# A change to a kernel

A Trainium2 kernel in Tile. Each change is traced through the code before it is run; then its result is given, and at the end why.

## The inputs

From the reference program:

~~~python
D_MODEL = 2048
BATCH = 1
SEQ = 256
DEPTH = 1
CHUNK = 64
N_META = 16
LEAD = 128
Q_BLOCK = 128
EPS = 1e-6
CONV_DIM = 512
CONV_W = 3
ML_HEADS = 4
ML_DK = 256
ML_DV = 256
ML_DIM = ML_HEADS * ML_DV
DA_HEADS = 4
DA_HD = 64
DA_VD = 2 * DA_HD
DA_DIM = DA_HEADS * DA_VD
D_FF = 5632
FFN_CONV_W = 3
N_BRANCH = 3
D_IN = 3 * CONV_DIM + 2 * ML_HEADS * ML_DK + 2 * ML_DIM + 2 * ML_HEADS + 4 * DA_HEADS * DA_HD + DA_DIM + N_BRANCH * D_MODEL
kernel_name = "hybrid_gated_conv_mlstm_diffattn_encoder"
_drawn_inputs = setup_inputs
def setup_inputs(seed: int = 0) -> dict:
    key = jax.random.key(seed)
    ks = jax.random.split(key, 24)
    nrm = lambda k, shape, s: jax.random.normal(k, shape, jnp.float32) * s
    b_if = jnp.stack([nrm(ks[5], (DEPTH, ML_HEADS), 0.1),
                      jnp.linspace(3.0, 6.0, ML_HEADS)[None, :] + nrm(ks[6], (DEPTH, ML_HEADS), 0.1)], axis=1)
    return {
        "x": nrm(ks[0], (BATCH, SEQ, D_MODEL), 1.0),
        "meta": nrm(ks[1], (N_META, D_MODEL), 1.0),
        "norm_mix": 1.0 + nrm(ks[2], (DEPTH, D_MODEL), 0.02),
        "w_in": nrm(ks[3], (DEPTH, D_MODEL, D_IN), D_MODEL ** -0.5),
        "conv_a": nrm(ks[4], (DEPTH, CONV_W, CONV_DIM), CONV_W ** -0.5),
        "b_if": b_if,
        "ml_norm": 1.0 + nrm(ks[7], (DEPTH, ML_DIM), 0.02),
        "da_lambda": nrm(ks[8], (DEPTH, 4, DA_HD), 0.1),
        "da_norm": 1.0 + nrm(ks[9], (DEPTH, DA_VD), 0.02),
        "w_br_a": nrm(ks[10], (DEPTH, CONV_DIM, D_MODEL), CONV_DIM ** -0.5),
        "w_br_m": nrm(ks[11], (DEPTH, ML_DIM, D_MODEL), ML_DIM ** -0.5),
        "w_br_d": nrm(ks[12], (DEPTH, DA_DIM, D_MODEL), DA_DIM ** -0.5),
        "w_out": nrm(ks[13], (DEPTH, D_MODEL, D_MODEL), D_MODEL ** -0.5),
        "norm_ffn": 1.0 + nrm(ks[14], (DEPTH, D_MODEL), 0.02),
        "w_up": nrm(ks[15], (DEPTH, D_MODEL, 2 * D_FF), D_MODEL ** -0.5),
        "conv_ffn": nrm(ks[16], (DEPTH, FFN_CONV_W, D_FF), FFN_CONV_W ** -0.5),
        "conv_ffn_b": nrm(ks[17], (DEPTH, D_FF), 0.02),
        "w_down": nrm(ks[18], (DEPTH, D_FF, D_MODEL), D_FF ** -0.5),
        "norm_f": 1.0 + nrm(ks[19], (D_MODEL,), 0.02),
    }
def setup_inputs(seed=0):
    import zlib
    import numpy as np
    out = dict(_drawn_inputs(seed))
    spreads = {}
    factors = {'ml_norm': 8.0, 'da_norm': 6.512, 'norm_ffn': 4.143, 'conv_ffn_b': 6.173, 'norm_f': 2.916}
    for name, (base, spread) in spreads.items():
        noise = np.random.default_rng([zlib.crc32(name.encode()), seed]).standard_normal(out[name].shape)
        drawn = base * np.exp(spread * noise) if base else spread * noise
        out[name] = __import__('jax').numpy.asarray(drawn.astype(out[name].dtype))
    for name, factor in factors.items():
        out[name] = (out[name] * factor).astype(out[name].dtype)
    return out
~~~

## The kernel

This version passes the check below. Parts that the changes do not touch are left out, as marked.

~~~python
from collections import deque
from contextlib import ExitStack
import numpy as np
import concourse.bass as bass
import concourse.tile as tile
from concourse import mybir
from concourse._compat import with_exitstack
F32 = mybir.dt.float32
F32R = mybir.dt.float32r
AF = mybir.ActivationFunctionType
ALU = mybir.AluOpType
PSUM = bass.MemoryType.PSUM
P = 128
DM = 2048
KT = DM // P
NMETA = 16
SEQ = 256
TOK = NMETA + SEQ
SKIP = NMETA - 2
TQ = TOK - SKIP
NH = 4
FF = 5632
FT = FF // P
FG = 2
FGT = FT // FG
EPS = 1e-6
NEG = -1.0e30
LAM_INIT = 0.2
BLK = 8
HOLD = 13
HEAD = 5
# ... lines 32 to 50 stand in the diff
    return off, o
COFF, CW = _const_layout()
def _constants():
    c = np.zeros((P, CW), np.float32)
    def put(name, a):
        o, n = COFF[name]
        c[: a.shape[0], o : o + n] = a
# ... lines 58 to 82 stand in the diff
    jobs = _jobs()
    out = []
    head, jobs = jobs[:HEAD], jobs[HEAD:]
    for k, n in STEPS:
        for (name, c0), _, _ in head:
            out += [(name, i, c0) for i in range(k, k + n)]
    for (name, c0), k0, K in jobs:
        out += [(name, i, c0) for i in range(k0, k0 + K)]
    return out
def _jobs():
    jobs = []
    base_d = [("w_in", COL_D + i * 128) for i in range(12)]
    w = lambda i: ("w_in", i * 128)
    ga = lambda b, ct: ("w_in", COL_D + 1536 + b * DM + ct * 128)
    for h in range(NH):
        for part in range(3):
            jobs.append((base_d[part * 4 + h], 0, KT))
    for i in range(4):
        for c in (C_AX, C_AC, C_AB):
            jobs.append((w(c + i), 0, KT))
    for ct in range(KT):
        jobs.append((ga(0, ct), 0, KT))
        jobs.append((("w_br_a", ct * 128), 0, 4))
    for h in range(NH):
        for c in (C_Q, C_K, C_V, C_O):
            for j in range(2):
                jobs.append((w(c + 2 * h + j), 0, KT))
    for ct in range(KT):
        jobs.append((ga(2, ct), 0, KT))
        jobs.append((("w_br_d", ct * 128), 0, 4))
    for ct in range(KT):
        jobs.append((ga(1, ct), 0, KT))
        jobs.append((("w_br_m", ct * 128), 0, 8))
    for ct in range(KT):
        jobs.append((("w_out", ct * 128), 0, KT))
    for g in range(FG):
        for f in range(g * FGT, (g + 1) * FGT):
            jobs.append((("w_up", f * 128), 0, KT))
            jobs.append((("w_up", FF + f * 128), 0, KT))
        for ct in range(KT):
            jobs.append((("w_down", ct * 128), g * FGT, FGT))
    return jobs
NSLAB = -(-len(_blocks()) // BLK)
class Stream:
    def __init__(self, nc, pools, src, tick, ahead, nraw):
        self.nc, self.src, self.tick = nc, src, tick
# ... lines 129 to 136 left out
    def load_to(self, i):
        while self.nload < min(i, NSLAB):
            t = self.praw.tile([P, BLK * P], F32, tag="raw", name="w_raw")
            for a in self.pieces(self.nload):
                self.nc.sync.dma_start(t[:, a], self.src[self.nload][:, a])
# ... lines 142 to 145 left out
    def split_to(self, i):
        while self.nsplit < min(i, NSLAB):
# ... lines 148 to 150 left out
            hi = self.psplit.tile([P, BLK * P], F32R, tag="hi", name="w_hi")
            lo = self.psplit.tile([P, BLK * P], F32R, tag="lo", name="w_lo")
            for a in self.pieces(s):
                self.nc.scalar.copy(hi[:, a], raw[:, a])
                self.nc.vector.tensor_tensor(lo[:, a], raw[:, a], hi.bitcast(F32)[:, a], op=ALU.subtract)
            self.part[s] = (hi, lo)
            self.nsplit += 1
            self.load_to(s + 1 + self.lead)
    def block(self):
        s, j = divmod(self.n, BLK)
        self.n += 1
        if j == 0:
            self.split_to(s + 1 + self.ahead)
            self.part.pop(s - 1, None)
            self.tick()
        hi, lo = self.part[s]
        return hi[:, j * P : (j + 1) * P], lo[:, j * P : (j + 1) * P]
@with_exitstack
def encoder_layer_kernel(ctx: ExitStack, tc, xT, wst, wif, vecs, eye, consts, outT):
    nc = tc.nc
    V, S, G, T = nc.vector, nc.scalar, nc.gpsimd, nc.tensor
    base = ctx.enter_context(tc.tile_pool(name="base", bufs=1))
    praw = ctx.enter_context(tc.tile_pool(name="praw", bufs=5))
    psplit = ctx.enter_context(tc.tile_pool(name="psplit", bufs=4))
    small = ctx.enter_context(tc.tile_pool(name="small", bufs=6))
    work = ctx.enter_context(tc.tile_pool(name="work", bufs=2))
    psum = ctx.enter_context(tc.tile_pool(name="psum", bufs=8, space=PSUM))
    def bank():
        return psum.tile([P, 512], F32, tag="ps", name="ps")
    vec = base.tile([P, VW], F32, name="vec")
    ident = base.tile([P, P], F32, name="ident")
    ones = base.tile([P, P], F32, name="ones")
    V.memset(ones, 1.0)
    nhalf = base.tile([P, 4], F32, name="nhalf")
    V.memset(nhalf, -0.5)
    warm = base.tile([P, 1], F32, name="warm")
    def vs(name, i=0, n=1):
        o = VEC[name][0] + i
# ... lines 189 to 195 stand in the diff
    def flush(all=False):
        while deferred and (all or deferred[0][0] <= now[0]):
            deferred.popleft()[1]()
# ... lines 199 to 210 stand in the diff
    done = set()
    def mark(key, g):
        yield from g
        done.add(key)
    def drain(key=None):
        while background if key is None else key not in done:
            tick()
    stream = Stream(nc, (praw, psplit), wst, tick, ahead=3, nraw=5)
    def mm3(o, xh, xl, k, c0, c1, start, stop):
        wh, wl = stream.block()
        T.matmul(o, wh, xh[:, k, c0:c1], start=start, stop=False)
        T.matmul(o, wh, xl[:, k, c0:c1], start=False, stop=False)
        T.matmul(o, wl, xh[:, k, c0:c1], start=False, stop=stop)
    def proj(K, xh, xl, ks, c0, c1, evac):
        ps = bank()
        o = ps[:, : c1 - c0]
        for i in range(K):
            mm3(o, xh, xl, ks + i, c0, c1, i == 0, i == K - 1)
        later(lambda: evac(o))
    def proj2(K, xhl, a, b, evac):
        o = bank()
        for k in range(K):
            wh, wl = stream.block()
            one = lambda: T.matmul(o, wh, xhl[:, k, :, a:b], start=(k == 0), stop=(k == K - 1))
            two = lambda: T.matmul(o[:, : b - a], wl, xhl[:, k, 0, a:b], start=False, stop=False)
            for f in ((one, two) if k < K - 1 else (two, one)):
                f()
        later(lambda: evac(o[:, : b - a], o[:, b - a :]))
    def split(hi, lo, src):
        S.copy(hi, src)
        V.tensor_tensor(lo, src, hi.bitcast(F32), op=ALU.subtract)
    def split_scaled(hi, lo, src, g):
        S.activation(hi, src, AF.Copy, scale=g)
        V.scalar_tensor_tensor(lo, src, g, hi.bitcast(F32), op0=ALU.mult, op1=ALU.subtract)
    def rstd_cols(acc, cols, out):
        ps = bank()
        n = len(cols)
        for j, (a, m) in enumerate(cols):
            T.matmul(ps[:m, j : j + 1], acc[:, a : a + m], ones[:, 0:1], start=True, stop=True)
        ms = small.tile([P, 4], F32, tag="ms", name="ms")
        V.memset(ms, 1.0)
        for j, (a, m) in enumerate(cols):
            V.tensor_scalar(ms[:m, j : j + 1], ps[:m, j : j + 1], 1.0 / DM, EPS, op0=ALU.mult, op1=ALU.add)
        G.tensor_tensor(out[:, :n], ms[:, :n], nhalf[:, :n], op=ALU.pow)
    def rstd_rows(cols, r, out):
        ps = bank()
        n = 0
        for j, (a, m) in enumerate(cols):
            dg = small.tile([P, P], F32, tag="dg", name="dg", bufs=2)
            V.tensor_scalar(dg[:m, :m], ident[:m, :m], r[:m, j : j + 1], None, op0=ALU.mult)
# ... lines 261 to 267 left out
    mixl = ExitStack()
    ymp = mstack.enter_context(tc.tile_pool(name="ymp", bufs=1))
    mix = mixl.enter_context(tc.tile_pool(name="mix", bufs=1))
    mwork = mixl.enter_context(tc.tile_pool(name="mwork", bufs=2))
    cst = mix.tile([P, CW], F32, name="cst")
    sqa = ymp.tile([P, TOK], F32, tag="y0", name="sqa")
    R = base.tile([P, TOK], F32, name="R")
# ... lines 275 to 282 left out
    def square(c, n):
        S.activation(x_sb[:, c : c + n, :], x_sb[:, c : c + n, :], AF.Square)
    nc.sync.dma_start(vec[:, :KT], vecs[:, :KT])
    load_x(S, *STEPS[0])
    load_x(S, *STEPS[1])
    S.activation(warm, ones[:, 0:1], AF.Copy, scale=ones[:, 0:1])
    for n, (c, w) in enumerate(STEPS):
# ... lines 290 to 293 left out
        for k in range(c, c + w):
            split_scaled(uh[:, k, :], ul[:, k, :], x_sb[:, k, :], vs("g_mix", k))
# ... lines 296 to 299 left out
    def square_sums():
        for n in (8, 4, 2, 1):
            dst = x_sb[:, 0:n, :] if n > 1 else sqa.unsqueeze(1)
            V.tensor_tensor(dst, x_sb[:, 0:n, :], x_sb[:, n : 2 * n, :], op=ALU.add)
    stream.lead = stream.nraw
    later(square_sums, HOLD - 4)
    later(lambda: rstd_cols(sqa, KTILES, rcol), HOLD - 2)
    later(lambda: rstd_rows(KTILES, rcol, R), HOLD - 1)
    def cc(name, rows=P, a=0, n=None):
        o, w = COFF[name]
        return cst[:rows, o + a : o + (w if n is None else a + n)]
    lamp = small.tile([P, 64], F32, tag="lamp", name="lamp", bufs=1)
    lam2 = mix.tile([P, 2], F32, name="lam2")
    nlam = mix.tile([P, 1], F32, name="nlam")
    dn = mix.tile([P, 1], F32, name="dn")
    def lam_setup():
        for j in range(2):
            V.scalar_tensor_tensor(lamp, vs("lam", 128 * j, 64), 1.0, vs("lam", 128 * j + 64, 64),
                                   op0=ALU.mult, op1=ALU.mult, accum_out=lam2[:, j : j + 1])
        S.activation(lam2, lam2, AF.Exp)
        V.tensor_tensor(nlam, lam2[:, 1:2], lam2[:, 0:1], op=ALU.subtract)
        V.tensor_scalar(nlam, nlam, LAM_INIT, None, op0=ALU.subtract)
        V.tensor_scalar(dn, vs("da_norm"), 1.0 - LAM_INIT, None, op0=ALU.mult)
    dqk = ymp.tile([P, NH, TQ + TOK], F32, tag="y0", name="dqk")
    dva = ymp.tile([P, NH, 3, P], F32, tag="y1", name="dva")
    dq = [dqk[:, h, :TQ] for h in range(NH)]
    dk = [dqk[:, h, TQ:] for h in range(NH)]
    dv = [dva[:, h] for h in range(NH)]
    ydh = mix.tile([P, NH, TQ], F32R, name="ydh")
# ... lines 329 to 354 stand in the diff
            V.tensor_tensor(vt, ps, R, op=ALU.mult)
            def g():
                put(vt, *dst)
                return
                yield
            background.appendleft(g())
        return f
    def dv_put(vt, h):
        ps = bank()
# ... lines 364 to 369 stand in the diff
        S.copy(dst[:m, 0:n], v3[:m, 0:n])
        m = DTILES[1][1]
        S.copy(dst[:m, n:w], v3[:m, n:w])
    d0 = mix.tile([P, DTILES[0][1]], F32, name="d0")
    G.memset(d0, 0.0)
    def rest(n):
        for _ in range(n):
            yield
    def diff_gen(h):
        mx = small.tile([P, 6], F32, tag="mx", name="mx")
# ... lines 380 to 386 stand in the diff
            if i < 2 and shared is None:
                shared = bank()
            for m in range(2):
# ... lines 390 to 395 stand in the diff
                V.tensor_tensor_reduce(p[:nq, :nk], ps[:nq, :nk], cc(f"dam{i}", nq), 1.0, NEG,
                                       op0=ALU.add, op1=ALU.max, accum_out=mx[:nq, c : c + 1])
                pm[i, m] = p
        V.tensor_scalar(mx, mx, -0.125, None, op0=ALU.mult)
        for i, (q0, nq, nk) in reversed(list(enumerate(QTILES))):
            for m in range(2):
                c = 2 * i + m
                p = pm[i, m]
                S.activation(p[:nq, :nk], p[:nq, :nk], AF.Exp, bias=mx[:nq, c : c + 1], scale=0.125,
                             accum_out=rs[:nq, c : c + 1])
        V.reciprocal(rs, rs)
        r3 = rs.rearrange("p (i m) -> p i m", m=2)
        V.tensor_scalar(r3[:, :, 1], r3[:, :, 1], nlam, None, op0=ALU.mult)
        for i, (q0, nq, nk) in reversed(list(enumerate(QTILES))):
            p0, p1 = (pm[i, m][:nq, :nk] for m in range(2))
            V.tensor_scalar(p0, p0, rs[:nq, 2 * i : 2 * i + 1], None, op0=ALU.mult)
            V.scalar_tensor_tensor(p0 if i else d0[:nq, :nk], p1, rs[:nq, 2 * i + 1 : 2 * i + 2], p0,
                                   op0=ALU.mult, op1=ALU.add)
        k1 = DTILES[1][0] + DTILES[1][1]
        V.memset(pm[1, 0][:, QTILES[1][2] : k1], 0.0)
        yield from rest(3)
        src = [d0, pm[1, 0], pm[2, 0]]
        pairs = [(j, i) for j in range(3) for i in (2, 1, 0) if DTILES[j][0] < QTILES[i][2]]
        ps = [bank(), bank()]
        aT = [mwork.tile([P, 3, P], F32, tag="aT", name="aT") for _ in range(2)]
        for n, (j, i) in enumerate(pairs):
            k0, m = DTILES[j]
            T.transpose(ps[n // 3][:m, n % 3 * P : n % 3 * P + P], src[i][:, k0 : k0 + m], ident)
        for b in range(2):
            m = DTILES[b][1]
            S.copy(aT[b][:m], ps[b][:m, : 3 * P].rearrange("p (j q) -> p j q", j=3))
        yield from rest(2)
        po = bank()
        for i in (2, 1, 0):
            mine = [(n, j) for n, (j, ii) in enumerate(pairs) if ii == i]
            for n, j in mine:
                m = DTILES[j][1]
                T.matmul(po[:, i * P : (i + 1) * P], aT[n // 3][:m, n % 3, :], dv[h][:m, j, :], start=(n == mine[0][0]), stop=(n == mine[-1][0]))
        os_ = mwork.tile([P, 3, P], F32, tag="sl", name="os")
        ss = small.tile([P, 8], F32, tag="ss", name="ss")
        for i in (2, 1, 0):
            S.activation(os_[:, i, :], po[:, i * P : (i + 1) * P], AF.Square, accum_out=ss[:, i : i + 1])
        V.tensor_scalar(ss[:, 4:7], ss[:, 0:3], 1.0 / P, EPS, op0=ALU.mult, op1=ALU.add)
        G.tensor_tensor(ss[:, 0:3], ss[:, 4:7], nhalf[:, 0:3], op=ALU.pow)
        for i in (2, 1, 0):
            S.activation(os_[:, i, :], po[:, i * P : (i + 1) * P], AF.Copy, scale=ss[:, i : i + 1])
        yield from rest(2)
        ps = bank()
        for i, (q0, nq, nk) in enumerate(QTILES):
# ... lines 445 to 447 left out
        ps = [bank() for _ in jobs]
        for k0, n in STEPS:
# ... lines 450 to 455 left out
    def job16(c0, c1, evac):
        proj(KT, uh, ul, 0, c0, c1, evac)
    later(lam_setup)
    parts = [part for h in range(NH) for part in (
        (SKIP, TOK, evac_scaled(dq[h], SKIP, TOK)), (0, TOK, evac_scaled(dk[h], 0, TOK)), (0, TOK, v_evac(dv_put, h)))]
    def start_heads(n):
        if n % 3 == 2:
            later(lambda h=n // 3: background.append(mark(("d", h), diff_gen(h))))
    head_jobs(parts[:HEAD], start_heads)
    for n in range(HEAD, len(parts)):
        job16(*parts[n])
        start_heads(n)
    yah = mix.tile([P, 4, TQ], F32R, tag="m0", name="yah")
    yal = mix.tile([P, 4, TQ], F32R, tag="m1", name="yal")
    NA = TQ + 2
    A0 = SKIP - 2
    for i in range(4):
        ax = mwork.tile([P, NA], F32, tag="ax", name="ax")
        pa = mwork.tile([P, NA], F32, tag="pa", name="pa")
        ya = mwork.tile([P, TQ], F32, tag="ya", name="ya")
        job16(A0, TOK, evac_scaled(ax, A0, TOK))
        def ac(ps, ax=ax, pa=pa, ya=ya, i=i):
            V.tensor_tensor(pa, ps, R[:, A0:TOK], op=ALU.mult)
            V.tensor_tensor(pa, pa, ax, op=ALU.mult)
            V.tensor_scalar(ya, pa[:, 0:TQ], vs("conv_a", i), None, op0=ALU.mult)
            for j in (1, 2):
                V.scalar_tensor_tensor(ya, pa[:, j : j + TQ], vs("conv_a", 4 * j + i), ya, op0=ALU.mult, op1=ALU.add)
        def ab(ps, ax=ax, ya=ya, i=i):
            V.tensor_tensor(ax[:, :TQ], ps, R[:, SKIP:TOK], op=ALU.mult)
            V.tensor_tensor(ya, ya, ax[:, :TQ], op=ALU.mult)
            split(yah[:, i, :], yal[:, i, :], ya)
        job16(A0, TOK, ac)
        job16(SKIP, TOK, ab)
    merged = base.tile([P, KT, TQ], F32, tag="acc", name="merged")
    def gate(ct, K, bh, bl, done):
        sg = work.tile([P, TQ], F32, tag="sg", name="sg")
        def ge(ps):
            V.tensor_tensor(sg, ps, R[:, SKIP:TOK], op=ALU.mult)
            S.activation(sg, sg, AF.Sigmoid)
        job16(SKIP, TOK, ge)
        proj(K, bh, bl, 0, 0, TQ, lambda ps: done(ct, sg, ps))
    def first(ct, sg, ps):
        V.tensor_tensor(merged[:, ct, :], ps, sg, op=ALU.mult)
    def second(ct, sg, ps):
        V.tensor_tensor(sg, ps, sg, op=ALU.mult)
        V.tensor_tensor(merged[:, ct, :], merged[:, ct, :], sg, op=ALU.add)
    for ct in range(KT):
        gate(ct, 4, yah, yal, first)
    wif_raw = mwork.tile([P, KT, 8], F32, tag="ax", name="wif_raw")
# ... lines 505 to 517 stand in the diff
            T.matmul(ps[:16, :TOK], wif2[:, k, :], uh[:, k, :], start=(k == 0), stop=False)
            T.matmul(ps[:16, :TOK], wif2[:, k, :], ul[:, k, :], start=False, stop=(k == KT - 1))
# ... lines 520 to 536 stand in the diff
        V.tensor_tensor(z2, z, z, op=ALU.mult)
        V.tensor_scalar(y, z2, 1.0 / 17, 1.0 / 15, op0=ALU.mult, op1=ALU.add)
# ... lines 539 to 635 stand in the diff
                V.tensor_tensor(so, ps, R[:, SKIP:TOK], op=ALU.mult)
# ... lines 637 to 644 stand in the diff
    drain()
    mixl.close()
    mh_stack = mstack
    mhp = mh_stack.enter_context(tc.tile_pool(name="mhp", bufs=1))
    mh = mhp.tile([P, KT, TQ], F32R, name="mh")
    ml = mhp.tile([P, KT, TQ], F32R, name="ml")
    def third(ct, sg, ps):
        second(ct, sg, ps)
        split(mh[:, ct, :], ml[:, ct, :], merged[:, ct, :])
    for ct in range(KT):
        gate(ct, 8, ym["h"], ym["l"], third)
    tick()
    h2 = base.tile([P, KT, TQ], F32, tag="acc", name="h2")
    fhl = base.tile([P, KT, 2, TQ], F32R, tag="u", name="fhl")
    fh, fl = fhl[:, :, 0, :], fhl[:, :, 1, :]
    acc = base.tile([P, TQ], F32, name="acc2")
    R2 = base.tile([P, TQ], F32, name="R2")
    rc2 = base.tile([P, 4], F32, name="rc2")
    for ct in range(KT):
        xr = mhp.tile([P, TQ], F32, tag="xr", name="xr", bufs=3)
        nc.sync.dma_start(xr, xT[:, ct, SKIP:TOK])
        def oe(ps, ct=ct, xr=xr):
            h = h2[:, ct, :]
            V.tensor_tensor(h, ps, xr, op=ALU.add)
            split_scaled(fh[:, ct, :], fl[:, ct, :], h, vs("g_ffn", ct))
            if ct == 0:
                S.activation(acc, h, AF.Square)
            else:
                sq = mhp.tile([P, TQ], F32, tag="sq2", name="sq2", bufs=2)
                S.activation(sq, h, AF.Square)
                G.tensor_tensor(acc, acc, sq, op=ALU.add)
        proj(KT, mh, ml, 0, 0, TQ, oe)
    F_TILES = [(0, 128), (128, 128), (256, 2)]
    flush(True)
    later(lambda: rstd_cols(acc, F_TILES, rc2), 1)
    later(lambda: rstd_rows(F_TILES, rc2, R2), 3)
    mstack.close()
    actp = ctx.enter_context(tc.tile_pool(name="actp", bufs=1))
    fwork = ctx.enter_context(tc.tile_pool(name="fwork", bufs=2))
    A = {}
    def up_a(f, t):
        def e(ps):
            a = fwork.tile([P, TQ], F32, tag="fa", name="fa")
            V.tensor_tensor(a, ps, R2, op=ALU.mult)
            V.tensor_scalar(t, a[:, 2:TQ], vs("conv_f", 2 * FT + f), vs("conv_fb", f), op0=ALU.mult, op1=ALU.add)
            for j in (1, 0):
                V.scalar_tensor_tensor(t, a[:, j : j + SEQ], vs("conv_f", j * FT + f), t, op0=ALU.mult, op1=ALU.add)
            S.activation(t, t, AF.Gelu)
# ... lines 693 to 704 left out
    for g in range(FG):
# ... lines 706 to 711 left out
        def down(ct, g=g):
            def e(*ps):
# ... lines 714 to 720 left out
                else:
                    sq = fwork.tile([P, SEQ], F32, tag="sq2", name="sq2")
                    S.activation(sq, h, AF.Square)
                    if ct == KT - 1:
                        last.append(sq)
                    else:
                        G.tensor_tensor(acc3, acc3, sq, op=ALU.add)
                S.activation(h, h, AF.Copy, scale=vs("g_f", ct))
# ... lines 729 to 736 left out
    ps = bank()
    for j in range(2):
        for a in (acc3, last[0]):
            T.matmul(ps[:, j : j + 1], a[:, j * P : (j + 1) * P], ones[:, 0:1], start=(a is acc3), stop=(a is not acc3))
    V.tensor_scalar(rc3[:, 2:4], ps[:, 0:2], 1.0 / DM, EPS, op0=ALU.mult, op1=ALU.add)
    G.tensor_tensor(rc3[:, 0:2], rc3[:, 2:4], nhalf[:, 0:2], op=ALU.pow)
    R3 = bank()
    for j in range(2):
        dg = small.tile([P, P], F32, tag="dg", name="dg", bufs=2)
        V.tensor_scalar(dg, ident, rc3[:, j : j + 1], None, op0=ALU.mult)
        T.matmul(R3[:, j * P : (j + 1) * P], ones, dg, start=True, stop=True)
    edges = [0, 1] + list(range(2, KT + 1, 2))
    for n, (a, b) in enumerate(zip(edges, edges[1:])):
        hv = h2[:, a:b, 2:TQ]
        V.tensor_tensor(hv, hv, R3[:, :SEQ].unsqueeze(1).broadcast_to([P, b - a, SEQ]), op=ALU.mult)
        (nc.sync, S)[n % 2].dma_start(outT[:, a:b, :], hv)
def kernel(**inputs):
    import concourse.bacc as _bacc
    import concourse.tile as _tile
    from concourse.bass_utils import run_bass_kernel_spmd as _run
    a = {k: np.asarray(v) for k, v in inputs.items()}
    f32 = np.float32
    x = np.concatenate([a["meta"], a["x"][0]], axis=0)
    xT = np.ascontiguousarray(x.T.reshape(KT, P, TOK).transpose(1, 0, 2))
    w = {"w_in": a["w_in"][0], "w_br_a": a["w_br_a"][0], "w_br_m": a["w_br_m"][0], "w_br_d": a["w_br_d"][0],
         "w_out": a["w_out"][0], "w_up": a["w_up"][0], "w_down": a["w_down"][0]}
    wst = np.zeros((NSLAB, P, BLK * P), f32)
    for b, (name, k, c0) in enumerate(_blocks()):
        s, j = divmod(b, BLK)
        wst[s, :, j * P : (j + 1) * P] = w[name][k * P : (k + 1) * P, c0 : c0 + P]
    wif = np.ascontiguousarray(w["w_in"][:, COL_IF : COL_IF + 8].reshape(KT, P, 8).transpose(1, 0, 2))
    cols = lambda v: v.reshape(-1, P).T
    conv = lambda v: np.concatenate([cols(v[j]) for j in range(3)], axis=1)
    rows = lambda v: np.broadcast_to(v.reshape(1, -1), (P, v.size))
    vecs = np.ascontiguousarray(np.concatenate([
# ... lines 772 to 778 stand in the diff
    for name, v in (("xT", xT), ("wst", wst), ("wif", wif), ("vecs", vecs), ("eye", np.eye(P, dtype=f32)), ("consts", _constants())):
        arrays[f"in_{name}"] = v
        args.append(nc.dram_tensor(f"in_{name}", v.shape, mybir.dt.from_np(v.dtype), kind="ExternalInput").ap())
    args.append(nc.dram_tensor("out_0", (P, KT, SEQ), F32, kind="ExternalOutput").ap())
    with _tile.TileContext(nc) as tc:
        encoder_layer_kernel(tc, *args)
    r = _run(nc, [arrays], core_ids=[0])
    o = np.asarray(r.results[0]["out_0"])
    return np.ascontiguousarray(o.transpose(2, 1, 0).reshape(1, SEQ, DM))
~~~

## The check

Each version is built for the chip and then run in the instruction-level simulator with its race detector on. The run must end, and the outputs must be finite and agree with the reference within bounds. A version can fail by a data race, a semaphore race, a deadlock, NaN or inf, wrong values, a read of memory that it has not written, or a refusal by the build. The simulator fills memory that was never written with NaN and refuses most reads of bytes that still belong to an earlier tile. Tile gives a tile its slot at its first write; tiles of one tag take their slots in the order in which the code first writes them, while other ready work may be reordered; a deadlock over slots is found when the kernel is built.

## Change 1, to the kernel above

~~~diff
--- before.py
+++ after.py
@@ -32,19 +32,18 @@
 STEPS = [(0, 1), (1, 1), (2, 2), (4, 2), (6, 2), (8, 2), (10, 2), (12, 2), (14, 2)]
 KTILES = [(0, 16), (16, 128), (144, 128)]
 QTILES = [(14, 2, 16), (16, 128, 144), (144, 128, 272)]
-ORIGIN = [15, 79, 207]
 DTILES = [(0, 100), (100, 86), (186, 86)]
+MQ = 86
+PCOL = [0, TQ, 2 * TQ - MQ]
+PW = 3 * (TQ - MQ)
+MID = 144
 C_AX, C_AB, C_AC, C_Q, C_K, C_V, C_O = 0, 4, 8, 12, 20, 28, 36
 COL_IF = 5632
 COL_D = COL_IF + 2 * NH
 def _const_layout():
     off, o = {}, 0
     for name, n in (
-        ("mlm0", 17), ("mlm1", 145), ("mlm2", 273),
-        ("dam0", 16), ("dam1", 144), ("dam2", 272),
-        ("nt0_0", 17), ("nt1_0", 145), ("nt1_1", 145),
-        ("nt2_0", 273), ("nt2_1", 273), ("nt2_2", 273),
-        ("sel", NH * 128),
+        ("dam0", 16), ("dam1", 144), ("dam2", 272), ("causal", PW),
     ):
         off[name] = (o, n)
         o += n
@@ -58,25 +57,19 @@
     for i, (q0, nq, nk) in enumerate(QTILES):
         t = q0 + np.arange(nq)[:, None]
         s = np.arange(nk)[None, :]
-        put(f"mlm{i}", np.concatenate([np.zeros((nq, 1)), np.where(s <= t, 0.0, NEG)], 1).astype(np.float32))
         cid = lambda a: np.where(a < NMETA, 0, 1 + (a - NMETA) // 64)
         put(f"dam{i}", np.where(cid(s) <= cid(t), 0.0, NEG).astype(np.float32))
-        for k, (k0, n) in enumerate(KTILES):
-            if k0 >= nk:
-                continue
-            tt = k0 + np.arange(n)[:, None]
-            ss = np.arange(-1, nk)[None, :]
-            a = (tt <= ORIGIN[i]).astype(np.float32) - (tt <= ss).astype(np.float32)
-            put(f"nt{i}_{k}", a)
-    sel = np.zeros((NH, NH, 128), np.float32)
-    for h in range(NH):
-        sel[h, h] = 1.0
-    put("sel", sel.reshape(NH, -1))
+    for k, (k0, n) in enumerate(DTILES):
+        t = np.arange(SKIP if k == 0 else k0, TOK)
+        a = np.full((P, t.size), NEG)
+        a[:n] = np.where(k0 + np.arange(n)[:, None] <= t[None, :], 0.0, NEG)
+        o = COFF["causal"][0] + PCOL[k]
+        c[:, o : o + t.size] = a
     return c
 VEC = {}
 VW = 0
 for _n, _w in (("g_mix", KT), ("g_ffn", KT), ("g_f", KT), ("conv_a", 12), ("ml_norm", 8), ("da_norm", 1),
-               ("conv_f", 3 * FT), ("conv_fb", FT), ("b_if", 8), ("lam", 256)):
+               ("conv_f", 3 * FT), ("conv_fb", FT), ("b_if", 2), ("lam", 256)):
     VEC[_n] = (VW, _w)
     VW += _w
 def _blocks():
@@ -189,7 +182,6 @@
         return vec[:, o : o + n]
     deferred = deque()
     background = deque()
-    nact = [1]
     now = [0]
     def later(fn, ticks=0):
         deferred.append((now[0] + 1 + ticks, fn))
@@ -199,12 +191,10 @@
     def tick():
         now[0] += 1
         if background and now[0] > HOLD:
-            i = 0
-            g = background[i]
-            background.remove(g)
+            g = background.popleft()
             try:
                 next(g)
-                background.insert(min(nact[0] - 1, len(background)), g)
+                background.appendleft(g)
             except StopIteration:
                 pass
         flush()
@@ -329,26 +319,6 @@
     ydl = mix.tile([P, NH, TQ], F32R, name="ydl")
     def evac_scaled(dst, c0, c1):
         return lambda ps: V.tensor_tensor(dst, ps, R[:, c0:c1], op=ALU.mult)
-    def token_copy(v3, n, dst, lo=None):
-        for a, b in ((slice(0, 16), slice(0, 1)), (slice(0, P), slice(1, n)))[: 1 if n == 1 else 2]:
-            S.copy(dst[a, b], v3[a, b])
-            if lo is not None:
-                V.tensor_tensor(lo[a, b], v3[a, b], dst[a, b].bitcast(F32), op=ALU.subtract)
-    def transpose_keys(src, nk, nq, dst, lo=None):
-        ps = bank()
-        n = 0
-        for j, (k0, m) in enumerate(KTILES):
-            if k0 < nk:
-                T.transpose(ps[:m, j * P : j * P + nq], src[:nq, k0 : k0 + m], ident[:nq, :nq])
-                n += 1
-        v3 = ps[:, 0 : 3 * P].rearrange("p (j q) -> p j q", j=3)
-        token_copy(v3[:, :, :nq], n, dst[:, :, :nq], None if lo is None else lo[:, :, :nq])
-        return n
-    def to_tokens(src, dst, lo=None):
-        ps = bank()
-        for j, (k0, m) in enumerate(KTILES):
-            T.transpose(ps[:m, j * P : (j + 1) * P], src[:, k0 : k0 + m], ident)
-        token_copy(ps[:, 0 : 3 * P].rearrange("p (j q) -> p j q", j=3), 3, dst, lo)
     def v_evac(put, *dst):
         def f(ps):
             vt = mwork.tile([P, TOK], F32, tag="vt", name="vt")
@@ -364,6 +334,29 @@
         for j, (k0, m) in enumerate(DTILES):
             T.transpose(ps[:m, j * P : (j + 1) * P], vt[:, k0 : k0 + m], ident)
         key_copy(dv[h], ps, 1)
+    def mv_evac(h, j):
+        def f(ps):
+            if j == 0:
+                vt2["t"] = mwork.tile([P, 2, TOK], F32, tag="vt", name="vt2")
+            vt = vt2["t"]
+            V.tensor_tensor(vt[:, j, :], ps, R, op=ALU.mult)
+            def g():
+                for ks in ((0,), (1, 2)):
+                    m = DTILES[ks[0]][1]
+                    ps = bank()
+                    for n, k in enumerate(ks):
+                        for i in range(2):
+                            c = n * 256 + i * P
+                            T.transpose(ps[:m, c : c + P], vt[:, i, DTILES[k][0] : DTILES[k][0] + m], ident)
+                    hi, lo = (v[:m, ks[0] : ks[-1] + 1, 0:256] for v in vh[h])
+                    src = ps[:m, : 256 * len(ks)].rearrange("p (k f) -> p k f", f=256)
+                    split(hi, lo, src)
+                return
+                yield
+            if j == 1:
+                background.appendleft(g())
+        return f
+    vt2 = {}
     def key_copy(dst, ps, n):
         m, w = DTILES[0][1], dst.shape[1]
         v3 = ps[:, 0 : w * P].rearrange("p (j q) -> p j q", j=w)
@@ -380,7 +373,7 @@
         rs = small.tile([P, 6], F32, tag="rs", name="rs")
         V.memset(mx, 0.0)
         V.memset(rs, 1.0)
-        pm = {}
+        pm, sc = {}, {}
         shared = None
         for i, (q0, nq, nk) in reversed(list(enumerate(QTILES))):
             a = q0 - SKIP
@@ -390,6 +383,10 @@
                 ps = bank() if i == 2 else shared[:, 2 * NMETA + 144 * m :] if i else shared[:, NMETA * m :]
                 r = slice(64 * m, 64 * m + 64)
                 T.matmul(ps[:nq, :nk], dq[h][r, a : a + nq], dk[h][r, :nk], start=True, stop=True)
+                sc[i, m] = ps
+        for i, (q0, nq, nk) in reversed(list(enumerate(QTILES))):
+            for m in range(2):
+                ps = sc[i, m]
                 p = mwork.tile([P, TOK], F32, tag=f"p{m}", name=f"p{m}") if i else small.tile(
                     [P, NMETA], F32, tag=f"pf{m}", name=f"pf{m}", bufs=2)
                 c = 2 * i + m
@@ -505,13 +502,16 @@
     wif2 = mwork.tile([P, KT, 16], F32R, tag="pa", name="wif2")
     eye2 = mix.tile([16, 8], F32, name="eye2")
     S.dma_start(wif_raw, wif)
-    lif = mix.tile([P, 3, 8], F32, name="lif")
-    crow = [mix.tile([NH, 1 + q[2]], F32, name=f"crow{i}") for i, q in enumerate(QTILES)]
-    nb = mix.tile([P, 3, NH], F32, name="nb")
+    ccol = mix.tile([P, 3, NH], F32, name="ccol")
+    ecol = mix.tile([P, 3, NH], F32, name="ecol")
+    dram = mixl.enter_context(tc.tile_pool(name="dram", bufs=1, space=bass.MemoryType.DRAM))
+    nrow = dram.tile([NH, PW], F32, name="nrow")
+    crow = dram.tile([NH, TOK], F32, name="crow")
+    erow = dram.tile([NH, TQ], F32, name="erow")
+    PADN = 2 * P
     def gates_gen():
         split(wif2[:, :, 0:8], wif2[:, :, 8:16], wif_raw)
         V.tensor_tensor(eye2, ident[:16, 0:8], ident[:16, 8:16], op=ALU.add)
-        V.memset(lif, 0.0)
         yield
         ps = bank()
         for k in range(KT):
@@ -520,17 +520,17 @@
         lr = mwork.tile([16, TOK], F32, tag="vt", name="lr")
         V.tensor_tensor(lr, ps[:16, :TOK], R[:16, :], op=ALU.mult)
         yield
-        ps = bank()
-        for j, (k0, m) in enumerate(KTILES):
-            T.matmul(ps[:m, 8 * j : 8 * j + 8], lr[:, k0 : k0 + m], eye2, start=True, stop=True)
-            V.tensor_tensor(lif[:m, j, :], ps[:m, 8 * j : 8 * j + 8], vs("b_if", 0, 8)[:m], op=ALU.add)
-        f = lif[:, :, 4:8]
-        y = small.tile([P, 3, 4], F32, tag="lsy", name="lsy")
-        z = small.tile([P, 3, 4], F32, tag="lsz", name="lsz")
-        z2 = small.tile([P, 3, 4], F32, tag="lsz2", name="lsz2")
+        ps, pf = bank(), bank()
+        T.matmul(pf[:NH, :TOK], eye2[:, 4:8], lr, start=True, stop=True)
+        T.matmul(ps[:NH, :TOK], eye2[:, 0:4], lr, start=True, stop=True)
+        t4 = lambda tag, n=TOK: mwork.tile([NH, n], F32, tag=tag, name="g_" + tag)
+        c, f, y, z, z2 = (t4(n) for n in ("p1", "p1", "ax", "pa", "ya"))
+        V.tensor_scalar(f, pf[:NH, :TOK], vs("b_if", 1)[:NH], None, op0=ALU.add)
+        V.tensor_scalar(c, ps[:NH, :TOK], vs("b_if", 0)[:NH], None, op0=ALU.add)
         V.tensor_scalar(z, f, -1.0, None, op0=ALU.mult)
         V.tensor_tensor(y, f, z, op=ALU.min)
         S.activation(y, y, AF.Exp)
+        yield
         V.tensor_scalar(z, y, 2.0, None, op0=ALU.add)
         V.reciprocal(z, z)
         V.tensor_tensor(z, z, y, op=ALU.mult)
@@ -539,97 +539,143 @@
         for d in (13, 11, 9, 7, 5, 3, 1):
             V.tensor_tensor(y, y, z2, op=ALU.mult)
             V.tensor_scalar(y, y, 1.0 / d, None, op0=ALU.add)
+            if d % 4 == 1:
+                yield
         V.tensor_tensor(y, y, z, op=ALU.mult)
         V.tensor_scalar(f, f, 0.0, None, op0=ALU.min)
         V.scalar_tensor_tensor(f, y, -2.0, f, op0=ALU.mult, op1=ALU.add)
-        for _ in range(5):
-            yield
-        for i, (q0, nq, nk) in enumerate(QTILES):
-            ps = bank()
-            kk = [j for j in range(3) if KTILES[j][0] < nk]
-            for j in kk:
-                m = KTILES[j][1]
-                T.matmul(ps[:NH, : 1 + nk], lif[:m, j, 4:8], cc(f"nt{i}_{j}", m), start=(j == 0), stop=False)
-            for j in kk:
-                k0, m = KTILES[j]
-                T.matmul(ps[:NH, 1 + k0 : 1 + k0 + m], lif[:m, j, 0:4], ident[:m, :m], start=False, stop=(j == kk[-1]))
-            V.tensor_copy(crow[i], ps[:NH, : 1 + nk])
-            ps = bank()
-            for j in kk:
-                m = KTILES[j][1]
-                T.matmul(ps[:nq, :NH], cc(f"nt{i}_{j}", m, 1 + q0, nq), lif[:m, j, 4:8], start=(j == 0), stop=(j == kk[-1]))
-            V.tensor_copy(nb[:nq, i, :], ps[:nq, :NH])
-            yield
+        lo, hi = slice(0, MID), slice(MID + P, MID + 2 * P)
+        one, two = (t4("p0", MID + 2 * P) for _ in range(2))
+        for t in (one, two):
+            V.memset(t, 0.0)
+        V.tensor_copy(one[:, lo], f[:, :MID])
+        V.tensor_scalar(one[:, hi], f[:, MID:], -1.0, None, op0=ALU.mult)
+        d = 1
+        while d <= P:
+            V.tensor_tensor(two[:, lo], one[:, lo], one[:, d : MID + d], op=ALU.add)
+            V.tensor_tensor(two[:, hi], one[:, hi], one[:, MID + P - d : MID + 2 * P - d], op=ALU.add)
+            one, two = two, one
+            d *= 2
+            if d == 8:
+                yield
+        V.tensor_tensor(c[:, :MID], c[:, :MID], one[:, 1 : MID + 1], op=ALU.add)
+        V.tensor_tensor(c[:, MID:], c[:, MID:], one[:, hi], op=ALU.add)
+        yield
+        S.dma_start(crow, c)
+        a, b = t4("aT", PADN + 1 + TOK), t4("sl", PADN + 1 + TOK)
+        for t in (a, b):
+            V.memset(t[:, :PADN], NEG)
+        V.tensor_copy(a[:, PADN : PADN + 1], one[:, 0:1])
+        V.tensor_copy(a[:, PADN + 1 :], c)
+        d = 1
+        while d <= TOK:
+            V.tensor_tensor(b[:, PADN:], a[:, PADN:], a[:, PADN - d : PADN + 1 + TOK - d], op=ALU.max)
+            a, b = b, a
+            d *= 2
+            if d == 16:
+                yield
+        mx = a[:, PADN + 1 + SKIP :]
+        nm = mwork.tile([NH, PW], F32, tag="hs", name="g_nm", bufs=1)
+        V.tensor_scalar(nm[:, :TQ], mx, -1.0, None, op0=ALU.mult)
+        for k in (1, 2):
+            V.tensor_copy(nm[:, PCOL[k] : PCOL[k] + TQ - k * MQ], nm[:, k * MQ : TQ])
+        e = y
+        n = MID - SKIP
+        V.tensor_tensor(e[:, :n], one[:, SKIP + 1 : MID + 1], nm[:, :n], op=ALU.add)
+        V.tensor_tensor(e[:, n:TQ], one[:, hi], nm[:, n:TQ], op=ALU.add)
+        yield
+        S.activation(e[:, :TQ], e[:, :TQ], AF.Exp)
+        S.dma_start(nrow, nm)
+        S.dma_start(erow, e[:, :TQ])
+        yield
+        yield
+        for k, (k0, m) in enumerate(DTILES):
+            S.dma_start(ccol[:m, k, :], crow[:, k0 : k0 + m].rearrange("h p -> p h"))
+            S.dma_start(ecol[:MQ, k, :], erow[:, k * MQ : (k + 1) * MQ].rearrange("h p -> p h"))
     qh, kh, vh, soh, ym = {}, {}, {}, {}, {}
-    def ml_gen(h, i):
-        q0, nq, nk = QTILES[i]
-        a = q0 - SKIP
-        st = small.tile([P, 8], F32, tag="st", name="st")
-        nm, den, em, r, ss = (st[:nq, j : j + 1] for j in range(5))
-        cps = bank()
-        T.matmul(cps[:nq, : 1 + nk], cc("sel", NH, h * P, nq), crow[i], start=True, stop=True)
-        qk = bank()
-        for j in range(2):
-            T.matmul(qk[:nq, :nk], qh[h][:, j, a : a + nq], kh[h][:, j, :nk], start=(j == 0), stop=(j == 1))
-        w = mwork.tile([P, 1 + TOK], F32, tag="p0", name="w")
-        V.tensor_tensor_reduce(w[:nq, : 1 + nk], cps[:nq, : 1 + nk], cc(f"mlm{i}", nq), 1.0, NEG,
-                               op0=ALU.add, op1=ALU.max, accum_out=nm)
-        V.tensor_scalar(nm, nm, -1.0, None, op0=ALU.mult)
-        S.activation(w[:nq, 1 : 1 + nk], w[:nq, 1 : 1 + nk], AF.Exp, bias=nm)
-        S.activation(em, nb[:nq, i, h : h + 1], AF.Exp, bias=nm)
-        V.scalar_tensor_tensor(w[:nq, 1 : 1 + nk], qk[:nq, :nk], 1.0 / 16, w[:nq, 1 : 1 + nk],
-                               op0=ALU.mult, op1=ALU.mult, accum_out=den)
-        V.scalar_tensor_tensor(r, den, -1.0, den, op0=ALU.mult, op1=ALU.max)
-        V.tensor_tensor(r, r, em, op=ALU.max)
+    def ml_gen(h):
+        w = mwork.tile([P, PW], F32, tag="p0", name="w")
+        S.dma_start(w, nrow[h : h + 1, :].broadcast_to([P, PW]))
+        yield from rest(2)
+        seg = [slice(PCOL[k], PCOL[k] + TQ - k * MQ) for k in range(3)]
+        V.tensor_tensor(w, w, cc("causal"), op=ALU.add)
+        for k, (k0, m) in enumerate(DTILES):
+            S.activation(w[:m, seg[k]], w[:m, seg[k]], AF.Exp, bias=ccol[:m, k, h : h + 1])
+        sc = [bank(), bank()]
+        for k, (k0, m) in enumerate(DTILES):
+            o = sc[0][:m, :TQ] if k == 0 else sc[1][:m, PCOL[k] - TQ : seg[k].stop - TQ]
+            for j in range(2):
+                T.matmul(o, kh[h][:, j, k0 : k0 + m], qh[h][:, j, k * MQ :], start=(j == 0), stop=(j == 1))
+        sh = mwork.tile([P, PW], F32R, tag="aT", name="sh")
+        sl = mwork.tile([P, PW], F32R, tag="sl", name="sl")
+        for n, m in enumerate((DTILES[0][1], DTILES[1][1])):
+            r = slice(n * TQ, (n + 1) * TQ)
+            V.scalar_tensor_tensor(w[:m, r], sc[n][:m, :TQ], 1.0 / 16, w[:m, r], op0=ALU.mult, op1=ALU.mult)
+            split(sh[:m, r], sl[:m, r], w[:m, r])
+        yield from rest(3)
+        va, vb = vh[h]
+        ps = [bank() for _ in range(3)]
+        for a in (2, 1, 0):
+            for k in range(a + 1):
+                m = DTILES[k][1]
+                c = PCOL[k] + (a - k) * MQ
+                sa, sb = sh[:m, c : c + MQ], sl[:m, c : c + MQ]
+                o = ps[a][:MQ, : 256 + 2]
+                T.matmul(o, sa, va[:m, k, :], start=(k == 0), stop=False)
+                T.matmul(o, sa, vb[:m, k, :], start=False, stop=False)
+                T.matmul(o, sb, va[:m, k, :], start=False, stop=(k == a))
+        st = small.tile([P, 12], F32, tag="st", name="st")
+        r, ss, t, fac = (st[:MQ, 3 * j : 3 * j + 3] for j in range(4))
+        for a in (2, 1, 0):
+            V.tensor_copy(t[:, a : a + 1], ps[a][:MQ, 256:257])
+        V.scalar_tensor_tensor(r, t, -1.0, t, op0=ALU.mult, op1=ALU.max)
+        V.tensor_tensor(r, r, ecol[:MQ, :, h], op=ALU.max)
         V.reciprocal(r, r)
-        yield
-        sh = mwork.tile([P, 3, P], F32R, tag="aT", name="sh")
-        sl = mwork.tile([P, 3, P], F32R, tag="sl", name="sl")
-        n = transpose_keys(w[:, 1:], nk, nq, sh, sl)
-        yield
-        ps = bank()
-        for j in range(n):
-            m = KTILES[j][1]
-            sa, sb, (va, vb) = sh[:m, j, :nq], sl[:m, j, :nq], vh[h]
-            T.matmul(ps[:nq, :256], sa, va[:m, j, :], start=(j == 0), stop=False)
-            T.matmul(ps[:nq, :256], sa, vb[:m, j, :], start=False, stop=False)
-            T.matmul(ps[:nq, :256], sb, va[:m, j, :], start=False, stop=(j == n - 1))
-        hs = mwork.tile([P, 256], F32, tag="hs", name="hs")
-        h2 = mwork.tile([P, 256], F32, tag="hsq", name="hsq")
-        S.activation(hs[:nq], ps[:nq, :256], AF.Copy, scale=r)
-        S.activation(h2[:nq], hs[:nq], AF.Square, accum_out=ss)
-        V.tensor_scalar(em, ss, 1.0 / 256, EPS, op0=ALU.mult, op1=ALU.add)
-        G.tensor_tensor(ss, em, nhalf[:nq, 0:1], op=ALU.pow)
-        V.tensor_scalar(h2[:nq], hs[:nq], ss, None, op0=ALU.mult)
-        yield
-        ps = bank()
-        for j in range(2):
-            T.transpose(ps[:, j * P : j * P + nq], h2[:nq, j * P : (j + 1) * P], ident[:nq, :nq])
-        y = mwork.tile([P, 2, P], F32, tag="p1", name="ymt")
-        V.tensor_tensor(y[:, :, :nq], ps[:, 0:256].rearrange("p (j q) -> p j q", j=2)[:, :, :nq],
-                        soh[h][:, :, a : a + nq], op=ALU.mult)
+        hs = mwork.tile([P, 3, 256], F32, tag="hs", name="hs", bufs=1)
+        for a in (2, 1, 0):
+            S.activation(hs[:MQ, a, :], ps[a][:MQ, :256], AF.Square, scale=r[:, a : a + 1], accum_out=ss[:, a : a + 1])
+        V.tensor_scalar(t, ss, 1.0 / 256, EPS, op0=ALU.mult, op1=ALU.add)
+        G.tensor_tensor(ss, t, nhalf[:MQ, 0:3], op=ALU.pow)
+        V.tensor_tensor(fac, ss, r, op=ALU.mult)
+        for a in (2, 1, 0):
+            S.activation(hs[:MQ, a, :], ps[a][:MQ, :256], AF.Copy, scale=fac[:, a : a + 1])
+        yield from rest(3)
         if not ym:
             ym["h"] = ymp.tile([P, 8, TQ], F32R, tag="y0", name="ymh")
             ym["l"] = ymp.tile([P, 8, TQ], F32R, tag="y1", name="yml")
-        ymh, yml = ym["h"], ym["l"]
-        split(ymh[:, 2 * h : 2 * h + 2, a : a + nq], yml[:, 2 * h : 2 * h + 2, a : a + nq], y[:, :, :nq])
+        ps = [bank(), bank()]
+        for j in range(2):
+            for a in range(3):
+                T.transpose(ps[j][:, a * MQ : (a + 1) * MQ], hs[:MQ, a, j * P : (j + 1) * P], ident[:MQ, :MQ])
+        for j in range(2):
+            y = mwork.tile([P, TQ], F32, tag="p1", name="ymt")
+            V.tensor_tensor(y, ps[j][:, :TQ], soh[h][:, j, :], op=ALU.mult)
+            split(ym["h"][:, 2 * h + j, :], ym["l"][:, 2 * h + j, :], y)
+    vhs = [[mix.tile([P, 3, 256 + 2], F32R, name=f"v{j}{n}") for n in "hl"] for j in range(2)]
+    def ones_columns():
+        c = small.tile([P, 2, 6], F32, tag="oc", name="oc", bufs=1)
+        V.memset(c[:, 0, :], 1.0)
+        V.memset(c[:, 1, :], 0.0)
+        for v in vhs:
+            for n, t in enumerate(v):
+                S.copy(t[:, :, 256:], c[:, n, :].rearrange("p (k e) -> p k e", k=3))
     qk_sb = [(mix.tile([P, 4, TQ], F32, tag=f"m{2 * j}", name=f"qh{j}"),
               mix.tile([P, 4, TOK], F32, tag=f"m{2 * j + 1}", name=f"kh{j}")) for j in range(2)]
     drain(("d", NH - 1))
-    nact[0] = 2
+    ones_columns()
     background.append(gates_gen())
     for h in range(NH):
         if h > 1:
-            drain(("m", h - 2, 0))
+            drain(("m", h - 2))
         qh[h], kh[h] = (t[:, 2 * (h % 2) : 2 * (h % 2) + 2, :] for t in qk_sb[h // 2])
-        vh[h] = [mix.tile([P, 3, 256], F32R, tag=f"vh{j}", name=f"vh{h}{j}", bufs=2) for j in range(2)]
+        vh[h] = vhs[h % 2]
         soh[h] = mix.tile([P, 2, TQ], F32, tag="so", name=f"so{h}", bufs=2)
         for j in range(2):
             job16(SKIP, TOK, evac_scaled(qh[h][:, j, :], SKIP, TOK))
         for j in range(2):
             job16(0, TOK, evac_scaled(kh[h][:, j, :], 0, TOK))
         for j in range(2):
-            job16(0, TOK, v_evac(to_tokens, *(v[:, :, j * P : (j + 1) * P] for v in vh[h])))
+            job16(0, TOK, mv_evac(h, j))
         for j in range(2):
             def oe(ps, h=h, j=j):
                 so = soh[h][:, j, :]
@@ -637,8 +683,7 @@
                 S.activation(so, so, AF.Sigmoid)
                 V.tensor_scalar(so, so, vs("ml_norm", 2 * h + j), None, op0=ALU.mult)
             job16(SKIP, TOK, oe)
-        for i in (2, 1, 0):
-            later(lambda h=h, i=i: background.append(mark(("m", h, i), ml_gen(h, i))))
+        later(lambda h=h: background.append(mark(("m", h), ml_gen(h))))
     for ct in range(KT):
         gate(ct, 4, ydh, ydl, second)
     tick()
@@ -772,7 +817,7 @@
         cols(a["norm_mix"][0]), cols(a["norm_ffn"][0]), cols(a["norm_f"]),
         conv(a["conv_a"][0]), cols(a["ml_norm"][0]), cols(a["da_norm"][0]),
         conv(a["conv_ffn"][0]), cols(a["conv_ffn_b"][0]),
-        rows(a["b_if"][0]), rows(a["da_lambda"][0]),
+        np.pad(a["b_if"][0].T, ((0, P - NH), (0, 0))), rows(a["da_lambda"][0]),
     ], axis=1))
     nc = _bacc.Bacc("TRN2", target_bir_lowering=False, num_devices=1)
     arrays, args = {}, []
~~~

### Trace

1. Hunks in order.
- Constants: `ORIGIN` goes; MQ=86, PCOL=[0,258,430], PW=516, MID=144.
- `_const_layout`, `_constants`: mlm/nt/sel are replaced by "causal" (516 columns); `b_if` is 2 wide, and the host pads its transpose to [128,2].
- `tick`: `nact` goes; one generator runs to its end before the next starts.
- `token_copy`, `transpose_keys`, `to_tokens` go; `mv_evac` is added (tag "vt", two banks, writes `vh[h]`).
- `diff_gen`: all score matmuls come first (`sc`), then the reductions.
- New `ccol`, `ecol`, and DRAM tiles `nrow`, `crow`, `erow`.
- `gates_gen` is rewritten on [4,n] rows; mwork tags p1, ax, pa, ya, p0, aT, sl, hs.
- `ml_gen(h)` is rewritten key-major; tags p0, aT, sl, hs, p1; 2+3+2 banks.
- `vhs` and `ones_columns` are added; drain keys become ("m",h).

2. Shapes. TQ=258. The segment widths are 258, 172, 86. PCOL gives 0:258, 258:430, 430:516. In `_constants`, t has 258, 172 (100..271) and 86 (186..271) entries. Query k·86 is token 14+86k = 100, 186, which equals the DTILES starts. In `sc[1]`, k=1 fills 0:172 and k=2 fills 172:258. The first group ends before the second one's `start`, which clears bits and not data (the Trainium skill, "PSUM — Partial Sum Buffer"). All sizes agree.

3. Slots in `gates_gen` (mwork bufs=2).
- "ax": `wif_raw`, then `y`. "pa": `wif2`, then `z`. "ya": `z2`. The earlier tiles of these tags are finished.
- "p1": `f` is written first, then `c`; both slots are used and no `diff_gen` is left after `drain(("d", NH - 1))`.
- "p0": `one`, `two`. "aT": `a`. "sl": `b`. "hs" (bufs=1): `nm`, released after its DMA and before `hs` of `ml_gen(0)`.
- "vt": could `lr` and `vt2` tie up? `lr` lives over ticks 2 and 3. A 16-block job is two ticks, so the first `vt2` write comes after five jobs, about tick 10.
- `w` of `ml_gen(0)` needs `one` or `two` released. Their last readers are earlier in code order.
No cycle appears.

4. Suffix and prefix scan, width 144+256=400. lo=0:144, hi=272:400, and the gap 144:272 is zeroed by `V.memset(t, 0.0)` on both tiles. d=1 reads 1:145 and 271:399. d=16 reads 16:160 and 256:384. d=128 reads 128:272 and 144:272. Every read is in bounds, and neither half reaches the other's data. Eight trips give a window of 256 ≥ 144. So `one[s]` = Σf(s..143) = F143−F(s−1). `c[:, :MID] += one[1:145]` adds F143−Fs, with column 144 being zero. The high half holds −(Fs−F143). Both give c = i − Fs + F143, and `one[:, 0:1]` = F143 is the initial-state term, as the old column s=−1 was.

5. Running max. The width is 256+273=529, and pad 0:256 is NEG in both tiles. d runs 1..256, nine trips. d=256 reads 0:273, and the window 512 covers 273. `b[:, PADN:]` is fully written on trip one. `mx` starts at 271 and has 258 columns for tokens 14..271. `e` = exp(F143−Ft−mx), the old `em`. The weight exp(c_s − mx_t) has a non-positive argument for s≤t. Masked entries add −1e30 before the Exp and give 0. These values stay finite.

6. Trace order of the gates against `ml_gen`. `gates_gen` is at the front of `background`. `ml_gen(0)` is appended behind it, and `tick` re-inserts at the left, so every `ccol`, `ecol` and `nrow` write is traced before its first read. The yields at d=13, 9, 5, 1 leave no bank open. `ps[:16]` is read before its yield. `ccol[:m]` is written for m=100/86/86 and read with the same m. `ecol[:86]` is written for all k. The DRAM hops are pool tiles, so the dependencies between store and load are tracked rather than left to queue order.

7. The column loads. `crow[:, k0 : k0 + m].rearrange("h p -> p h")` has a last dimension stepping 272 elements. The Trainium skill, "DMA: Bandwidth & Descriptors", says this lowers to one descriptor per element: 400 descriptors at most, far below the 65,535 limit. The transposed view is on the DRAM side, the dtype is unchanged, and the broadcast is on the source. These are legal forms on the chip. Whether the builder accepts an element-wise DMA without a flag, the skill does not say.

8. `mv_evac`. For j=0 it allocates `vt2`; for j=1 it queues `g` at the left, with `vt` bound in the closure. ks=(0,) fills 100×256. ks=(1,2) fills 86×512, exactly one bank. Is `vh[h]` written before `ml_gen(h)` reads it? `g` runs on the next tick, while `ml_gen(h)` is queued two jobs later. `vh[h]` in `g` names the closure's h. Can head h+2 overwrite `vhs[h % 2]` early? `drain(("m", h - 2))` precedes its jobs and closes this. For h=2, `ml_gen(1)` uses the other pair. Columns 256:258 come from `ones_columns`, written on all partitions before any read.

9. `ml_gen` partitions. `w` is fully written by the broadcast DMA. For r=0:258, rows :100 are exponentiated, multiplied and split. For r=258:516, rows :86 are. The value matmuls read columns: a=2 gives c=172, 344, 430; a=1 gives 86, 258; a=0 gives 0. Each reads 86 columns with m rows matching the written rows. Within the value group, hi·1 + hi·0 + lo·1 in column 256 gives the denominator. Each `a` has its own bank with `start` on k=0, and N=258 is even and ≤512.

10. Statistics. `st` columns: r 0:3, ss 3:6, t 6:9, fac 9:12. `t` is copied out of PSUM first, so no Vector instruction takes two PSUM inputs. `ss` is written through `accum_out`, as in the old form. Square with scale r gives (r·x)², and fac = rstd·r. GpSimd touches SBUF only. Vector and Scalar reads of `ps[a]` share a bank, and Tile serializes such pairs within a tile. The final transposes write [128,86] at columns 0, 86, 172 and cover the 258 columns read.

11. PSUM slots. Each generator step reads its banks before it yields. At most three banks are open in `ml_gen`, plus about two projection banks, out of 8. `diff_gen` opens three (two for i=2, plus `shared`). In `shared` the ranges 32:176, 176:320, 0:16 and 16:32 are disjoint single matmuls. The `proj` evacuation is normally flushed in the same `tick` after the background step.

12. SBUF. `cst` shrinks from 2558 to 948 columns (−6.4 KB); `crow` and `lif` go (−1.8 KB). Growth per partition: p0 +2.0 KB, aT and sl +1.2 KB each, vt +2.2 KB, hs +1 KB, hsq −2 KB, `vhs` +0.1 KB. The net change is a small decrease.

13. Tail. `ml_gen(2)` and `ml_gen(3)` run during the gate loop. `ym` takes y0/y1 after `dqk` and `dva` are dead.

14. Weighing. No printed line shows a certain fault. The single origin F143 makes the fp32 sums somewhat larger, a small rounding effect. The riskiest new access is the DRAM round trip with the element-wise `rearrange("h p -> p h")` loads. `S.dma_start(crow, c)` and `S.dma_start(erow, e[:, :TQ])`, traced earlier on pool tiles, close its ordering. A build refusal remains possible but is not shown. The forecast is a pass.

Verdict before the run: it passes the check (chance of passing: 62 in 100).

### Result

The version failed with a data race.

~~~text
PsumBankConflict: PSUM bank conflict (core 0): PE WRITE(ps_715) and the earlier PE WRITE(ps_715) both use PSUM bank 4, partitions 0-31, and nothing orders them: the earlier instruction is PE instruction #375 and engine PE is only synchronized with PE instructions through #296. PSUM collision: two Tensor Engine matmuls from different row tiles (stationary operands at SBUF partitions 0 and 64, tiling mode 64x128) write the same PSUM bank quadrant (partitions 0-127 and 0-127) without ordering. The PE array runs different row tiles of one tiling mode concurrently; on trn2 this is NRT error 1004 (PSUM_COLLISION) at 4 or more fp32 columns per matmul and silently wrong sums at 1-2 columns.
Prior Instruction I-716 :  PE Matmult out=[dt.float32@ps_715_set+32:[[512, 128], [1, 144]]] in=[dt.float32@dqk_214_set+258:[[2120, 64], [1, 144]], dt.float32@dqk_214_set+2:[[2120, 64], [1, 128]]] start_tensor_calc=True stop_tensor_calc=True tile_size=(64, 128) tile_position=(0, 0) 
Current Instruction I-717 :  PE Matmult out=[dt.float32@ps_715_set+176:[[512, 128], [1, 144]]] in=[dt.float32@dqk_214_set+135938:[[2120, 64], [1, 144]], dt.float32@dqk_214_set+135682:[[2120, 64], [1, 128]]] start_tensor_calc=True stop_tensor_calc=True tile_size=(64, 128) tile_position=(64, 0) 
~~~

## Trying a fix

The message names two PE writes to `ps_715`, columns 32:176 (prior, `tile_position=(0, 0)`) and 176:320 (current, `tile_position=(64, 0)`). They are the `i == 1` scores: `r` starts at partition 0 for `m == 0` and 64 for `m == 1`, and both go to `shared`. Formerly the Vector read of the first stood between the two matmuls and ordered them. Change 1 stores `sc[i, m] = ps` and moves every read into a second loop, so only queue order remains, and disjoint columns do not help. The `i == 0` pair has the same slip. A repair must keep the row tiles in different banks. One bank per `m` holds 272 + 144 + 16 = 432 columns, keeps the matmuls first, and takes two banks instead of three.

~~~diff
--- before.py
+++ after.py
@@ -375,11 +375,9 @@
         V.memset(rs, 1.0)
         pm, sc = {}, {}
-        shared = None
+        pair = [bank(), bank()]
         for i, (q0, nq, nk) in reversed(list(enumerate(QTILES))):
             a = q0 - SKIP
-            if i < 2 and shared is None:
-                shared = bank()
             for m in range(2):
-                ps = bank() if i == 2 else shared[:, 2 * NMETA + 144 * m :] if i else shared[:, NMETA * m :]
+                ps = pair[m][:, (416, 272, 0)[i] :]
                 r = slice(64 * m, 64 * m + 64)
                 T.matmul(ps[:nq, :nk], dq[h][r, a : a + nq], dk[h][r, :nk], start=True, stop=True)
~~~

Each bank now receives matmuls from one row tile only, at columns 0:272, 272:416 and 416:432, within 512. Each score is a single `start=True, stop=True` matmul, so a later start clears bits and leaves the earlier data. Open banks fall from three to two, which should not bring a slot deadlock. The message comes from the run, so the build had accepted the DRAM loads; the rewritten gates and `ml_gen` values remain the main unseen risk. Chance of passing: 82 in 100.

The patched version passed the check.

The run confirms that one bank per `m` removes the conflict, and shows no second fault; the patched version was not run on a chip. The patch cures the fault and keeps all the matmuls first. It gives up the separate `i == 2` banks, so their reads now wait for the smaller scores. "A repair must keep the row tiles in different banks" is too strong: a read that orders the two matmuls, as before the change, also serves.

## Why change 1 failed

The rule comes from the Trainium skill, "PSUM — Partial Sum Buffer": TensorE writes from different row tiles must not be in flight together in one bank × quadrant. Before the change `V.tensor_tensor_reduce` protected these lines, because Tile orders two engines on one bank of a tile: the second matmul waited for that read, which waited for the first. A run on the chip can fail too: the page reports status 1004 at four or more fp32 columns per matmul.

The trace in hindsight. Step 11 drew the wrong conclusion from a true count: "In `shared` the ranges 32:176, 176:320, 0:16 and 16:32 are disjoint single matmuls." It took disjoint columns for safety and never looked at the operands' start partitions, though the diff printed `r = slice(64 * m, 64 * m + 64)`. Step 1 noted "all score matmuls come first (`sc`), then the reductions", but no step listed the waits that left with the reductions.

Step 14's "No printed line shows a certain fault" was therefore false, and the step ranked the DRAM round trip as the main risk. The build accepted those loads, and the patched version passed with them unchanged.

Step 12 miscounted: the old `cst` had 435+432+1126+512 = 2505 columns, not 2558, so it shrinks by 6228 bytes. Step 13 placed `ml_gen(2)` too late: it needs nine ticks, and the eight 16-block jobs of head 3 give sixteen, so it ends before the gate loop. Step 1's "one generator runs to its end before the next starts" leaves out the generators queued with `background.appendleft(g())`, which cut in for one tick. None of these slips bears on the failure.

To carry over. When a change moves a PSUM read out from between two matmuls, or puts two matmuls into one bank, check whether those matmuls start at different operand partitions (different row tiles) and write one bank × quadrant. In one tiling mode, disjoint columns and queue order do not protect them.
